# A change to a kernel

A Trainium2 kernel in Tile. Each change is traced through the code before it is run; then its result is given, and at the end why.

## The inputs

From the reference program:

~~~python
D_MODEL = 1024
BATCH = 1
SEQ = 512
DEPTH = 1
MLA_HEADS = 8
MLA_Q_RANK = 384
MLA_KV_RANK = 256
MLA_NOPE_DIM = 64
MLA_ROPE_DIM = 32
MLA_V_DIM = 64
MLA_QK_DIM = MLA_NOPE_DIM + MLA_ROPE_DIM
FOX_HEADS = 8
FOX_HEAD_DIM = 64
FOX_WIDTH = FOX_HEADS * FOX_HEAD_DIM
MIX_WIDTH = MLA_HEADS * MLA_V_DIM + FOX_WIDTH
ROPE_THETA = 10000.0
BLOCK_Q = 128
IN_SPLITS = (MLA_Q_RANK, MLA_KV_RANK, MLA_ROPE_DIM, FOX_WIDTH, FOX_WIDTH, FOX_WIDTH, FOX_HEADS)
IN_WIDTH = sum(IN_SPLITS)
PEER_HEADS = 8
N_KEYS = 128
N_EXPERTS = N_KEYS * N_KEYS
PEER_QDIM = 256
PEER_HALF = PEER_QDIM // 2
PEER_TOPK = 16
PEER_CHUNK = 64
EPS = 1e-6
kernel_name = "hybrid_mla_fox_peer_adaln_layer"
_drawn_inputs = setup_inputs
def setup_inputs(seed: int = 0) -> dict:
    key = jax.random.key(seed)
    ks = jax.random.split(key, 24)
    f32 = jnp.float32
    D = D_MODEL
    def nrm(k, shape, scale):
        return jax.random.normal(k, shape, f32) * scale
    def gain(k, n):
        return 1.0 + 0.02 * jax.random.normal(k, (n,), f32)
    x = jax.random.normal(ks[0], (BATCH, SEQ, D), f32)
    c = jax.random.normal(ks[1], (BATCH, D), f32)
    offset = jax.random.randint(ks[2], (BATCH, 1), 0, 1024, dtype=jnp.int32)
    positions = (offset + jnp.arange(SEQ, dtype=jnp.int32)[None, :]).astype(jnp.int32)
    return {
        "x": x,
        "c": c,
        "positions": positions,
        "w_ada": nrm(ks[3], (D, 6 * D), 0.5 * D ** -0.5),
        "b_ada": nrm(ks[4], (6 * D,), 0.01),
        "norm1_g": gain(ks[5], D),
        "w_in": nrm(ks[6], (D, IN_WIDTH), D ** -0.5),
        "mla_qa_g": gain(ks[7], MLA_Q_RANK),
        "mla_kva_g": gain(ks[8], MLA_KV_RANK),
        "w_uq": nrm(ks[9], (MLA_Q_RANK, MLA_HEADS * MLA_QK_DIM), MLA_Q_RANK ** -0.5),
        "w_ukv": nrm(ks[10], (MLA_KV_RANK, MLA_HEADS * (MLA_NOPE_DIM + MLA_V_DIM)), MLA_KV_RANK ** -0.5),
        "mla_q_g": gain(ks[11], MLA_QK_DIM),
        "mla_k_g": gain(ks[12], MLA_QK_DIM),
        "fox_q_g": gain(ks[13], FOX_HEAD_DIM),
        "fox_k_g": gain(ks[14], FOX_HEAD_DIM),
        "b_f": 2.0 + 0.5 * jax.random.normal(ks[15], (FOX_HEADS,), f32),
        "w_o": nrm(ks[16], (MIX_WIDTH, D), MIX_WIDTH ** -0.5),
        "norm2_g": gain(ks[17], D),
        "w_pq": nrm(ks[18], (D, PEER_HEADS * PEER_QDIM), D ** -0.5),
        "sub_keys": nrm(ks[19], (PEER_HEADS, 2, N_KEYS, PEER_HALF), PEER_HALF ** -0.5),
        "peer_u": nrm(ks[20], (N_EXPERTS, D), D ** -0.5),
        "peer_v": nrm(ks[21], (N_EXPERTS, D), PEER_HEADS ** -0.5),
    }
def setup_inputs(seed=0):
    import zlib
    import numpy as np
    out = dict(_drawn_inputs(seed))
    spreads = {}
    factors = {'b_ada': 5.929,
     'norm1_g': 8.0,
     'mla_qa_g': 8.0,
     'mla_kva_g': 8.0,
     'mla_q_g': 8.0,
     'mla_k_g': 8.0,
     'fox_q_g': 8.0,
     'fox_k_g': 8.0,
     'b_f': 4.512,
     'norm2_g': 6.703}
    for name, (base, spread) in spreads.items():
        noise = np.random.default_rng([zlib.crc32(name.encode()), seed]).standard_normal(out[name].shape)
        drawn = base * np.exp(spread * noise) if base else spread * noise
        out[name] = __import__('jax').numpy.asarray(drawn.astype(out[name].dtype))
    for name, factor in factors.items():
        out[name] = (out[name] * factor).astype(out[name].dtype)
    return out
~~~

## The kernel

This version passes the check below. Parts that the changes do not touch are left out, as marked.

~~~python
import math
from contextlib import ExitStack, nullcontext
import numpy as np
import concourse.bass as bass
import concourse.bacc as bacc
import concourse.tile as tile
from concourse import mybir
from concourse.bass_utils import run_bass_kernel_spmd
F32 = mybir.dt.float32
F32R = mybir.dt.float32r
F16 = mybir.dt.float16
I32 = mybir.dt.int32
U16 = mybir.dt.uint16
AF = mybir.ActivationFunctionType
OP = mybir.AluOpType
AX = mybir.AxisListType
PSUM = bass.MemoryType.PSUM
P = 128
S = 512
D = 1024
KD = D // P
NT = S // P
H = 8
QR, KVR, ND, RD, VD = 384, 256, 64, 32, 64
QK = ND + RD
FD = 64
EPS = 1e-6
NK = 128
TOPK = 16
NE = NK * NK
PAIRS = [(a, b) for a in range(TOPK) for b in range(TOPK) if (a + 1) * (b + 1) <= TOPK]
NP = len(PAIRS)
BIG = 1e30
SPARSE = 3
DENSE = [0, 1, 2]
ND_T = len(DENSE) * P
GT = 16
NG = ND_T // GT
GI = 8
GSCALE = 4096.0
OT = 8
EARLY = 15
AHEAD = 20
def pair_runs():
    runs, col, a = [], 0, 0
    while a < TOPK:
        nb = TOPK // (a + 1)
        a2 = a
        while a2 < TOPK and TOPK // (a2 + 1) == nb:
            a2 += 1
        runs.append((col, a, a2 - a, nb))
        col += (a2 - a) * nb
        a = a2
    return runs
def pipe(tasks, lag=1):
    live, tasks, n = [], iter(tasks), 0
    while True:
        t = next(tasks, None)
        if t is not None:
            live.append((n, t))
        elif not live:
            return
        for s, g in reversed(live):
            if (n - s) % lag == 0 and next(g, live) is live:
                live = [x for x in live if x[1] is not g]
        n += 1
        yield
class Layer:
    def __init__(self, ctx, tc, I, out):
        self.tc, self.nc, self.I, self.out = tc, tc.nc, I, out
        pool = lambda name, bufs=1, **k: ctx.enter_context(tc.tile_pool(name=name, bufs=bufs, **k))
        self.cp = pool("cp")
        self.g8p = pool("g8", 2)
        self.k3p = pool("k3", 6)
        self.k2p = pool("k2", 7)
        self.wk = pool("wk", 2)
        self.ps = pool("ps", 6, space=PSUM)
        self.ps2 = pool("ps2", 2, space=PSUM)
        self.dr = pool("dr", 1, space=bass.MemoryType.DRAM)
        self.ohp = pool("oh", 4)
        self.top = ctx.enter_context(ExitStack())
        self.k4p = self.top.enter_context(tc.tile_pool(name="k4", bufs=12))
        self.q4p = self.top.enter_context(tc.tile_pool(name="q4", bufs=8))
        self.w4p = self.top.enter_context(tc.tile_pool(name="w4", bufs=4))
        self.l4p = self.top.enter_context(tc.tile_pool(name="l4", bufs=4))
    def bank(self, shape=(P, 512), name="bank"):
        return self.ps.tile(list(shape), F32, name=name, tag="bank")
    def bank2(self):
        return self.ps2.tile([P, 512], F32, name="bank2", tag="bank2")
    def k4(self, shape, name, dt=F32):
        return self.k4p.tile(list(shape), dt, name=name, tag="k4")
    def q4(self, shape, name, dt=F32):
        return self.q4p.tile(list(shape), dt, name=name, tag="q4")
    def k3(self, shape, name, dt=F32):
        return self.k3p.tile(list(shape), dt, name=name, tag="k3")
    def k2(self, shape, name, dt=F32):
        return self.k2p.tile(list(shape), dt, name=name, tag="k2")
    def g8(self, shape, name):
        return self.g8p.tile(list(shape), F32, name=name, tag="g")
    def oh(self, shape, name, dt=F32):
        return self.ohp.tile(list(shape), dt, name=name, tag="oh")
    def o4(self, shape, name):
        return self.oh(shape, name, F32)
    def dn(self, shape, name, dt=F32, bufs=1):
        return self.dp.tile(list(shape), dt, name=name, tag=name, bufs=bufs)
    def w4(self, shape, name, dt=F32):
        return self.w4p.tile(list(shape), dt, name=name, tag="w4")
    def l4(self, shape, name, dt=F32):
        return self.l4p.tile(list(shape), dt, name=name, tag="l4")
    def w8(self, shape, name):
        return self.dn(shape, "w8", F32, 4)
    def sm(self, shape, name, dt=F32, bufs=None):
        return self.wk.tile(list(shape), dt, name=name, tag=name, **({"bufs": bufs} if bufs else {}))
    def rsqrt(self, out, ss, n, inv):
        g = self.nc.gpsimd
        t = self.sm([P, 16], "rst", bufs=4)[:, :n]
        g.tensor_scalar(t, ss, inv, EPS, op0=OP.mult, op1=OP.add)
        g.tensor_tensor(out=out, in0=t, in1=self.mhalf[:, :n], op=OP.pow)
    def transposes(self, srcs, evac, rows=P):
        for j0 in range(0, len(srcs), 4):
            n = min(4, len(srcs) - j0)
            pb = self.bank()
            for j in range(n):
                self.nc.tensor.transpose(pb[:rows, j * P:(j + 1) * P], srcs[j0 + j], self.ident)
            evac(j0, n, pb[:rows, :n * P].rearrange("p (n t) -> p n t", n=n))
    def ecopy(self, dst, src, i=0):
        if i % 2:
            self.nc.vector.tensor_copy(dst, src)
        else:
            self.nc.scalar.copy(dst, src)
    def into(self, dst, i=0):
        return lambda j, n, p: self.ecopy(dst[:, j:j + n, :], p, i + j // 4)
    def apart(self, dst, k0):
        def f(j, n, p):
            hi, lo = (t[:, k0 + j:k0 + j + n, :] for t in dst)
            self.nc.scalar.copy(hi, p)
            self.nc.vector.tensor_tensor(out=lo, in0=p, in1=hi, op=OP.subtract)
        return f
    def scaled(self, dst, a, b=None):
        def f(j, n, p):
            for q in range(n):
                d, s, x = dst(j + q), p[:, q, :], j + q
                if x % 2:
                    if b is None:
                        self.nc.vector.tensor_scalar(d, s, a[:, x:x + 1], None, op0=OP.mult)
                    else:
                        self.nc.vector.tensor_scalar(d, s, a[:, x:x + 1], b[:, x:x + 1], op0=OP.mult, op1=OP.add)
                else:
                    self.nc.scalar.activation(d, s, AF.Identity, scale=a[:, x:x + 1],
                                              bias=0.0 if b is None else b[:, x:x + 1])
        return f
    def mm(self, pb, lhs, rhs, kd):
        for k in range(kd):
            self.nc.tensor.matmul(pb, lhs(k), rhs(k), start=(k == 0), stop=(k == kd - 1))
    def setup(self):
        nc, cp, I = self.nc, self.cp, self.I
        v = nc.vector
        self.csb = cp.tile([P, KD], F32, name="csb")
        nc.sync.dma_start(self.csb, I["c"])
        self.cols = cp.tile([P, 6 * KD], F32, name="cols")
        nc.scalar.dma_start(self.cols, I["cols"])
        nc.scalar.activation(self.csb, self.csb, AF.Silu)
        self.x = [None] * NT
        self.wt = {}
        self.mods, self.last_load = {}, None
        self.mhalf = cp.tile([P, 16], F32, name="mhalf")
        v.memset(self.mhalf, -0.5)
        jp = self.k4([P, P], "jp")
        nc.gpsimd.iota(jp, pattern=[[1, P]], base=0, channel_multiplier=-1, allow_small_or_imprecise_dtypes=True)
        self.ident = cp.tile([P, P], F32, name="ident")
        v.tensor_scalar(self.ident, jp, 0.0, None, op0=OP.is_equal)
        self.tri = cp.tile([P, P], F32, name="tri")
        v.tensor_scalar(self.tri, jp, 0.0, None, op0=OP.is_ge)
        self.ones = cp.tile([P, P], F32, name="ones")
        v.memset(self.ones, 1.0)
        self.mask = cp.tile([P, S], F32, name="mask")
        v.memset(self.mask, 0.0)
        v.tensor_scalar(self.mask[:, S - P:], jp, 0.0, BIG, op0=OP.is_gt, op1=OP.mult)
    def tables(self):
        nc, cp, I = self.nc, self.cp, self.I
        v = nc.vector
        self.io = cp.tile([P, P], F32, name="io")
        nc.gpsimd.iota(self.io, pattern=[[1, P]], base=0, channel_multiplier=0, allow_small_or_imprecise_dtypes=True)
        self.io16 = cp.tile([P, NK, OT], F16, name="io16")
        v.tensor_copy(self.io16, self.io[:, :, None].to_broadcast([P, NK, OT]))
        self.qcol_a = cp.tile([QK, 1], F32, name="qcol_a")
        self.qcol_b = cp.tile([FD + 2, 1], F32, name="qcol_b")
        g = cp.tile([ND, 4], F32, name="gcols")
# ... lines 189 to 196 left out
        self.latg = cp.tile([P, 5], F32, name="latg")
        nc.scalar.dma_start(self.latg, I["lat_g"])
        self.bf = cp.tile([P, H], F32, name="bf")
        nc.scalar.dma_start(self.bf, I["b_f"].to_broadcast([P, H]))
        self.logf = [cp.tile([P, H], F32, name=f"logf{i}") for i in range(NT)]
        self.rope_tables()
    def rope_tables(self):
# ... lines 204 to 207 left out
        pos = cp.tile([P, NT], I32, name="pos")
        nc.scalar.dma_start(pos, I["pos"])
        frq = cp.tile([P, hf], F32, name="frq")
# ... lines 211 to 213 left out
        posf = cp.tile([P, NT], F32, name="posf")
# ... lines 215 to 237 left out
        for j, name in enumerate("qk"):
            g1 = rg[:, j * RD:j * RD + hf][:, None, :].to_broadcast([P, NT, hf])
            g2 = rg[:, j * RD + hf:(j + 1) * RD][:, None, :].to_broadcast([P, NT, hf])
            c = cp.tile([P, NT, RD], F32, name="rc_" + name)
            s = cp.tile([P, NT, RD], F32, name="rs_" + name)
            v.tensor_tensor(out=c[:, :, :hf], in0=cs, in1=g1, op=OP.mult)
            v.tensor_tensor(out=c[:, :, hf:], in0=cs, in1=g2, op=OP.mult)
            v.scalar_tensor_tensor(out=s[:, :, :hf], in0=sn, scalar=-1.0, in1=g2, op0=OP.mult, op1=OP.mult)
            v.tensor_tensor(out=s[:, :, hf:], in0=sn, in1=g1, op=OP.mult)
            self.rope[name] = (c, s)
    def load(self, out, in_):
        self.nc.sync.dma_start(out, in_)
    def wload(self, src, alloc):
        kd, n = src.shape[1:]
        step = max(1, (4 if alloc == self.g8 else 2) * 512 // n)
        parts = []
        for k in range(0, kd, step):
            w = alloc([P, min(step, kd - k), n], "w")
            with self.tc.issue_after(self.last_load.ins) if alloc == self.g8 else nullcontext():
                t = self.nc.sync.dma_start(w, src[:, k:min(kd, k + step), :])
            if alloc != self.g8:
                self.last_load = t
            parts.append(w)
        return lambda k: parts[k // step][:, k % step, :]
    def mod_sums(self, w, n=KD):
        v = self.nc.vector
        acc = self.k3([P, 512], "macc")
        v.tensor_scalar(acc, w(0), self.csb[:, 0:1], None, op0=OP.mult)
        for k in range(1, n):
            v.scalar_tensor_tensor(out=acc, in0=w(k), scalar=self.csb[:, k:k + 1], in1=acc, op0=OP.mult, op1=OP.add)
        return acc
    def mod_cols(self, j, name, bias, gain=None, n=KD, halves=(0, 1)):
        nc = self.nc
        t = self.mods[name]
        for half in halves:
            w = self.wload(self.I["w_ada"][j, half], self.g8 if n == KD else self.q4 if half == 0 else self.oh if gain is None else self.l4)
            acc = self.mod_sums(w, n)
            yield
            pb = self.bank2()
            cs = slice(half * 4, half * 4 + 4)
            for q in range(4):
                qs = slice(q * P, (q + 1) * P)
                for k in range(n, KD):
                    nc.tensor.matmul(pb[:, q:q + 1], w(k)[:, qs], self.csb[:, k:k + 1], start=(k == n), stop=False)
                nc.tensor.matmul(pb[:, q:q + 1], acc[:, qs], self.ones[:, 0:1], start=(n == KD), stop=True)
            nc.vector.tensor_tensor(out=t[:, cs], in0=pb[:, :4], in1=self.cols[:, bias * KD:][:, cs], op=OP.add)
            if gain is not None:
                nc.vector.scalar_tensor_tensor(out=t[:, cs], in0=t[:, cs], scalar=1.0,
                                               in1=self.cols[:, gain * KD:][:, cs], op0=OP.add, op1=OP.mult)
    def mod_row(self, j, name, row, new, alloc):
        nc = self.nc
        t = self.mods[name] = new([P, D], name)
        for half in range(2):
            c = slice(half * 512, (half + 1) * 512)
            b = self.k3([P, 512], name + "b")
            acc = self.mod_sums(self.wload(self.I["w_ada"][j, half], alloc))
            self.load(b, self.I["rows"][row:row + 1, c].to_broadcast([P, 512]))
            yield
            pb = self.bank2()
            nc.tensor.matmul(pb, self.ones, acc, start=True, stop=True)
            nc.vector.tensor_tensor(out=t[:, c], in0=pb, in1=b, op=OP.add)
    def normed_T(self, dst, x, a, b):
        nc = self.nc
        h = self.k4([P, D], "xn")
        ss, rstd = self.sm([P, 1], "nss"), self.sm([P, 1], "nrs")
        nc.scalar.activation(h, x, AF.Square, accum_out=ss)
        self.rsqrt(rstd, ss, 1, 1.0 / D)
        nc.vector.tensor_scalar(h, x, rstd, None, op0=OP.mult)
        yield
        self.transposes([h[:, k * P:(k + 1) * P] for k in range(KD)], self.scaled(dst, a, b))
    def weights(self, i, name, alloc):
        if (i // 2, name) not in self.wt:
            self.wt[i // 2, name] = self.wload(self.I[name], alloc)
        return self.wt[i // 2, name]
    def halves(self, i, name, src, engs, new=None):
        if (i // 2, name) not in self.wt:
            kd, n = src.shape[1:]
            his, los = [], []
            for k in range(0, kd, 2):
# ... lines 317 to 319 left out
                self.nc.scalar.copy(hi, w)
                engs[k // 2 % len(engs)].tensor_tensor(out=lo, in0=w, in1=hi, op=OP.subtract)
                his += [hi[:, x, :] for x in range(2)]
                los += [lo[:, x, :] for x in range(2)]
            self.wt[i // 2, name] = his.__getitem__, los.__getitem__
        return self.wt[i // 2, name]
    def mm3(self, pb, lhs, rhs, kd):
        pe = self.nc.tensor
        for k in range(kd):
            (lh, ll), (rh, rl) = (tuple(f(k) for f in t) for t in (lhs, rhs))
            pe.matmul(pb, lh, rh, start=(k == 0), stop=False)
            pe.matmul(pb, lh, rl, start=False, stop=False)
            pe.matmul(pb, ll, rh, start=False, stop=(k == kd - 1))
    def w_in(self, i, name):
        v, g = self.nc.vector, self.nc.gpsimd
        new = {"w_c0": self.oh, "w_c1": self.oh, "w_fq": self.k4, "w_fv": self.oh}.get(name) if i > 1 else None
        return self.halves(i, name, self.I[name], (g, g, v) if i > 1 else (v, g), new)
    def part(self, f, hl, engs):
        for q in range(0, KD, 4):
            hi, lo, src = (t[:, q:q + 4] for t in (*hl, f))
            self.nc.scalar.copy(hi, src)
            engs[q // 4].tensor_tensor(out=lo, in0=src, in1=hi, op=OP.subtract)
    def hidden(self, i, T):
        nc = self.nc
        x = self.k4([P, D], "x")
        self.load(x, self.I["x"][i * P:(i + 1) * P, :])
        f = x.rearrange("p (k t) -> p k t", k=KD)
        yield from self.normed_T(lambda k: f[:, k, :], x, self.mods["a1"], self.mods["b1"])
        T["hT"] = [self.k4([P, KD, P], "hT" + z, F32R) for z in "hl"]
        self.part(f, T["hT"], (nc.vector, nc.gpsimd))
    def times_h(self, pb, i, T, name):
        self.mm3(pb, [lambda k, z=z: T["hT"][z][:, k, :] for z in range(2)], self.w_in(i, name), KD)
    def latent_q(self, i, T):
        nc, v = self.nc, self.nc.vector
        pq = self.bank()
        self.times_h(pq[:, :QR], i, T, "w_c0")
        T["cl"] = cl = self.k3([P, QR + KVR], "cl")
        T["ssl"] = ss = self.sm([P, 3], "ssl", bufs=NT)
        rs = self.sm([P, 1], "rslq")
        nc.scalar.activation(cl[:, :QR], pq[:, :QR], AF.Square, accum_out=ss[:, 0:1], scale=QR ** -0.5)
        self.rsqrt(rs, ss[:, 0:1], 1, 1.0)
        v.tensor_scalar(cl[:, :QR], pq[:, :QR], rs, None, op0=OP.mult)
        yield
# ... lines 363 to 380 left out
    def forget(self, i, T):
# ... lines 382 to 398 left out
        for j in range(i + 1):
            nc.tensor.matmul(pb[:, :H], self.tri if j == i else self.ones, self.logf[j],
                             start=(j == 0), stop=(j == i))
        T["fcum"] = self.sm([P, H], "fcum", bufs=NT)
        v.tensor_copy(T["fcum"], pb[:, :H])
    def mla_tile(self, i, T):
# ... lines 405 to 408 left out
        HQ = H // 2
# ... lines 410 to 427 left out
        for a in range(2):
            hs = slice(a * HQ, (a + 1) * HQ)
            v.tensor_tensor(out=qa[:, hs], in0=q3[a], in1=rs[:, 0, hs][:, :, None].to_broadcast([P, HQ, QK]), op=OP.mult)
        v.tensor_tensor(out=ka[:, :, :ND], in0=k3, in1=rs[:, 1][:, :, None].to_broadcast([P, H, ND]), op=OP.mult)
# ... lines 432 to 452 left out
    def head_transposes(self, dst, src, rows, gain):
        def ev(j, n, p):
            if gain is None:
                self.nc.vector.tensor_copy(dst[:, j:j + n, :], p)
            else:
                self.nc.scalar.activation(dst[:, j:j + n, :], p, AF.Identity, scale=gain)
        self.transposes([src[:, h, :] for h in range(H)], ev, rows)
# ... lines 460 to 476 left out
    def fox_v(self, i, T):
        pb = self.bank()
        self.times_h(pb, i, T, "w_fv")
        T["V"] = self.q4([P, 2, H, VD], "V")
        self.nc.scalar.copy(T["V"][:, 1].rearrange("p h d -> p (h d)"), pb)
        yield
    def head(self, i, T, g, h):
        nc, v = self.nc, self.nc.vector
        n = (i + 1) * P
        Q, K = (("Qa", "Ka"), ("Qb", "Kb"))[g]
        A = T[i].setdefault("att", {})
# ... lines 488 to 491 left out
        for j in range(i + 1):
            nc.tensor.matmul(ps[:, j * P:(j + 1) * P], T[i][Q][:, h, :], T[j][K][:, h, :], start=True, stop=True)
        s = self.k2([P, S], "s")
        v.tensor_tensor_reduce(out=s[:, :n], in0=ps[:, :n], in1=self.mask[:, S - n:], op0=OP.add, op1=OP.min,
# ... lines 496 to 505 left out
        for j in range(i + 1):
            nc.tensor.matmul(po[:, p0:p0 + 2 * VD], pT[:, j, :], T[j]["V"][:, g, h // 2 * 2:h // 2 * 2 + 2, :],
                             start=(j == 0), stop=(j == i))
        if h % 4 < 3:
# ... lines 510 to 524 left out
    def heads(self, i, T):
        return [self.head(i, T, g, h) for g in (1, 0) for h in range(H)]
    def w_o(self, i, half):
        return self.halves(i, f"w_o{half}", self.I["w_o"][half], (self.nc.vector, self.nc.gpsimd))
    def out_proj(self, i, T, half):
        nc = self.nc
        if half == 0:
            self.x[i] = self.k4([P, D], "x1")
            self.load(self.x[i], self.I["x"][i * P:(i + 1) * P, :])
        w = self.w_o(i, half)
        if i == 2 and half == 0:
            self.mods["g1"] = self.k4([P, D], "g1")
            self.load(self.mods["g1"], self.g1d.to_broadcast([P, D]))
        cs = slice(half * 512, (half + 1) * 512)
        pb = self.bank()
        self.mm3(pb, [lambda k, z=z: T["oT"][z][:, k, :] for z in range(2)], w, KD)
        t = self.k2([P, 512], "og")
        nc.vector.tensor_tensor(out=t, in0=pb, in1=self.mods["g1"][:, cs], op=OP.mult)
        (nc.vector if half else nc.gpsimd).tensor_tensor(out=self.x[i][:, cs], in0=self.x[i][:, cs], in1=t, op=OP.add)
        if half == 1:
            nc.scalar.dma_start(self.xd[i], self.x[i])
        yield
    def w_pq(self, i, c):
        v, g = self.nc.vector, self.nc.gpsimd
        return self.halves(i, f"w_pq{c}", self.I["w_pq"][c], (v,) if c == 0 else (v, g))
    def queries(self, group, T, c):
        nc = self.nc
        n = len(group) * P
        G = T[group[0]]
        w = self.w_pq(group[0], c)
        h = [lambda k, z=z: G["h2"][z][k // 4][:, k % 4, :] for z in range(2)]
        keys = self.k2([P, 4, NK], "keys")
        self.load(keys, self.I["keys"][c])
        qT = (self.oh([P, 4, n], "qpT", F32) if group[0] == 0 else self.k4([P, 4, n], "qpT"))
        for j in range(4):
            pb = self.bank()
            self.mm3(pb[:, :n], [lambda k, z=z: w[z](k)[:, j * P:(j + 1) * P] for z in range(2)], h, KD)
            self.ecopy(qT[:, j, :], pb[:, :n], j)
            if j == 1 and c < 3:
                self.w_pq(group[0], c + 1)
            if j < 3:
                yield
        yield
        for a in range(len(group)):
            pb = self.bank()
            for j in range(4):
                nc.tensor.matmul(pb[:, j * NK:(j + 1) * NK], qT[:, j, a * P:(a + 1) * P], keys[:, j, :],
                                 start=True, stop=True)
            i = group[a]
            sc = T[i]["sc", c] = self.k2([P, 4, NK], "sc")
            nc.scalar.copy(sc.rearrange("p a b -> p (a b)"), pb)
    def best(self, i, T, c):
        if c == 0:
            T["tv"] = self.sm([P, H, 2, TOPK], "tv", bufs=2)
            T["ti"] = self.sm([P, H, 2, TOPK], "ti", U16, bufs=2)
        for j in range(4):
            s2 = self.sm([P, NK], "sc2", bufs=1)
            h, z = 2 * c + j // 2, j % 2
            self.top16(T["sc", c][:, j, :], s2, T["tv"][:, h, z], T["ti"][:, h, z])
    def choose(self, i, T, hh):
        if hh == 0:
            T["e"] = tuple(self.cp.tile([P, H, TOPK], dt, name=x + str(i)) for x, dt in (("ids", I32), ("gate", F32)))
            self.chosen[i] = tuple(t.rearrange("p h k -> p (h k)") for t in T["e"])
        hs = slice(4 * hh, 4 * hh + 4)
        yield from self.select(T["tv"][:, hs], T["ti"][:, hs], *(t[:, hs] for t in T["e"]))
    def hidden2(self, i, group, T):
        nc = self.nc
        if i == group[0]:
            new = self.q4 if i else self.k4
            T[i]["h2"] = [[new([P, KD // 2, len(group) * P], x, F32R) for _ in range(2)] for x in ("h2hi", "h2lo")]
        ts = slice(group.index(i) * P, (group.index(i) + 1) * P)
        f = self.x[i].rearrange("p (k t) -> p k t", k=KD)
        yield from self.normed_T(lambda k: f[:, k, :], self.x[i], self.mods["a2"], self.mods["b2"])
        for q in range(2):
            (hi, lo), src = (z[q][:, :, ts] for z in T[group[0]]["h2"]), f[:, 4 * q:4 * q + 4]
            nc.scalar.copy(hi, src)
            nc.gpsimd.tensor_tensor(out=lo, in0=src, in1=hi, op=OP.subtract)
            if i in DENSE:
                for z, h in enumerate((hi, lo)):
                    nc.scalar.dma_start(self.hd[z, :, 4 * q:4 * q + 4, DENSE.index(i) * P:][:, :, :P], h.bitcast(F32))
        if i == SPARSE:
            h2 = self.k4([P, KD, P], "h2")
            self.transposes([f[:, k, :] for k in range(KD)], self.into(h2))
            nc.scalar.dma_start(self.h2d, h2)
    def dense_h2(self):
        nc = self.nc
        self.top.close()
        self.dp = self.top.enter_context(self.tc.tile_pool(name="dense", bufs=1, reuse_waits="tile"))
        self.hhi, self.hlo = ([self.dn([P, KD // 2, ND_T], x + str(q), F32R) for q in range(2)] for x in ("hhi", "hlo"))
        self.us = {0: self.u_load(0)}
        for q in range(2):
            for z, hs in enumerate((self.hhi, self.hlo)):
                nc.gpsimd.dma_start(hs[q], self.hd[z, :, 4 * q:4 * q + 4])
    def top16(self, src, scratch, vals, idx):
        v = self.nc.vector
        v.max(out=vals[:, :8], in_=src)
        v.max_index(out=idx[:, :8], in_max=vals[:, :8], in_values=src)
        v.match_replace(out=scratch, in_to_replace=vals[:, :8], in_values=src, imm_value=-3e38)
        v.max(out=vals[:, 8:], in_=scratch)
        v.max_index(out=idx[:, 8:], in_max=vals[:, 8:], in_values=scratch)
    def select(self, tv, ti, ids, gate):
        nc = self.nc
        v, g = nc.vector, nc.gpsimd
        R = 4
        t1 = self.sm([P, R, 2, TOPK], "tif")
        v.tensor_copy(t1.rearrange("p r z k -> p (r z k)"), ti.rearrange("p h z k -> p (h z k)"))
        v.tensor_scalar(t1[:, :, 0, :], t1[:, :, 0, :], float(NK), None, op0=OP.mult)
        cand, cid = self.sm([P, R, NP], "cand"), self.sm([P, R, NP], "cid")
        for eng, src, dst in ((v, tv, cand), (g, t1, cid)):
# ... lines 634 to 640 left out
        yield
        ts, tp = self.sm([P, R, TOPK], "ts"), self.sm([P, R, TOPK], "tp", U16)
        tpf, idf = self.sm([P, R, TOPK], "tpf"), self.sm([P, R, TOPK], "idf")
        c2 = self.sm([P, NP], "c2")
        for r in range(R):
            self.top16(cand[:, r], c2, ts[:, r], tp[:, r])
        v.tensor_copy(tpf, tp)
        yield
        gs, tg = self.sm([P, R], "gs"), self.sm([P, R, TOPK], "tg")
        g.tensor_tensor(out=tg, in0=ts, in1=ts[:, :, 0:1].to_broadcast([P, R, TOPK]), op=OP.subtract)
        nc.scalar.activation(tg, tg, AF.Exp)
        for r in range(R):
# ... lines 653 to 659 left out
        g.tensor_tensor(out=gate, in0=tg, in1=gs[:, :, None].to_broadcast([P, R, TOPK]), op=OP.mult)
    def gate_matrix(self, i, ids, gate):
        nc = self.nc
        v = nc.vector
        e = self.k3([P, 3, P], "e")
        ei = self.sm([P, 2, P], "ei", I32, bufs=1)
        v.tensor_scalar(ei[:, 0], ids, 7, None, op0=OP.logical_shift_right)
        v.tensor_scalar(ei[:, 1], ids, NK - 1, None, op0=OP.bitwise_and)
        v.tensor_copy(e[:, :2], ei)
        nc.scalar.activation(e[:, 2], gate, AF.Copy, scale=GSCALE)
        eT = self.k3([P, 3, P], "eT")
        pb = self.bank2()
        for q in range(3):
            nc.tensor.transpose(pb[:, q * P:(q + 1) * P], e[:, q], self.ident)
        v.tensor_copy(eT.rearrange("p a b -> p (a b)"), pb[:, :3 * P])
        t0 = DENSE.index(i) * P
        e16 = self.sm([P, 4, P], "e16", F16, bufs=1)
        v.tensor_copy(e16[:, :3], eT[:, :3])
        v.tensor_tensor(out=e16[:, 3], in0=eT[:, 2], in1=e16[:, 2], op=OP.subtract)
        g16 = lambda t: t.rearrange("p (j t) -> p j t", t=OT)
        for c in range(P // GT):
            st = self.g8([P, NK, GT], "gst")
            for q in range(0, GT, OT):
                late = i == DENSE[-1] and q
                o12, hl = (self.dn([P, 2, NK, OT], y, F16, 2) if late else self.oh([P, 2, NK, OT], x, F16)
                           for x, y in (("o12", "vt"), ("ohl", "vhi")))
                bc = lambda z: e16[:, z, c * GT + q:c * GT + q + OT][:, None, :].to_broadcast([P, NK, OT])
                v.tensor_tensor(out=o12[:, 0], in0=self.io16, in1=bc(0), op=OP.is_equal)
                v.tensor_tensor(out=o12[:, 1], in0=self.io16, in1=bc(1), op=OP.is_equal)
                self.last_onehot = v.tensor_tensor(out=hl[:, 0], in0=o12[:, 0], in1=bc(2), op=OP.mult)
                nc.gpsimd.tensor_tensor(out=hl[:, 1], in0=o12[:, 0], in1=bc(3), op=OP.mult)
                for t4 in range(0, OT, 4):
                    pb = self.bank2()
                    for t in range(4):
                        for z in range(2):
                            nc.tensor.matmul(pb[:, t * P:(t + 1) * P], o12[:, 1, :, t4 + t], hl[:, z, :, t4 + t],
                                             start=(z == 0), stop=(z == 1))
                    nc.scalar.activation(st[:, :, q + t4:q + t4 + 4].rearrange("p i t -> p t i"),
                                         pb.rearrange("p (t i) -> p t i", t=4), AF.Copy, scale=1.0 / GSCALE)
                yield
            g = t0 // GT + c
            nc.scalar.dma_start(self.G[:, :, g].rearrange("b j i t -> j b i t"), st.rearrange("j (b i) t -> j b i t", i=GI))
    def gather(self, table, ids, k):
        t = self.oh([P, D], "gat", F32)
        self.nc.gpsimd.indirect_dma_start(out=t, out_offset=None, in_=self.I[table],
                                          in_offset=bass.IndirectOffsetOnAxis(ap=ids[:, k:k + 1], axis=0))
        return t
    def sparse_steps(self, i):
        nc = self.nc
        v = nc.vector
        n = H * TOPK
        ids, gate = self.chosen[i]
        a = self.cp.tile([P, n], F32, name="sact")
        w = self.cp.tile([P, n], F32, name="swgt")
        self.y = self.dn([P, D], "y")
        scr = self.k3([P, D], "scr", mybir.dt.bfloat16)
        h2 = self.dn([P, D], "h2")
        self.load(h2, self.h2d.rearrange("p k t -> p (k t)"))
        for b in range(0, n + TOPK, TOPK):
            for q in range(TOPK):
                if b < n:
                    k = b + q
                    u = self.gather("peer_u", ids, k)
                    v.tensor_tensor_reduce(out=scr, in0=u, in1=h2, op0=OP.mult, op1=OP.add, scale=1.0, scalar=0.0,
                                           accum_out=a[:, k:k + 1])
                    yield
                if b:
                    k = b - TOPK + q
                    t = self.gather("peer_v", ids, k)
                    if k == 0:
                        v.tensor_scalar(self.y, t, w[:, 0:1], None, op0=OP.mult)
                    else:
                        v.scalar_tensor_tensor(out=self.y, in0=t, scalar=w[:, k:k + 1], in1=self.y,
                                               op0=OP.mult, op1=OP.add)
                    yield
            if b < n:
                s = slice(b, b + TOPK)
                nc.scalar.activation(w[:, s], a[:, s], AF.Gelu_apprx_tanh)
                v.tensor_tensor(out=w[:, s], in0=w[:, s], in1=gate[:, s], op=OP.mult)
    def split(self, src, name, eng):
        nc = self.nc
        hi, lo = (self.dn(src.shape, name + x, F32R, 2) for x in ("hi", "lo"))
        nc.scalar.copy(hi, src)
        eng.tensor_tensor(out=lo, in0=src, in1=hi, op=OP.subtract)
        return hi, lo
    def dense(self):
        self.ge = {}
        self.acc = None
        self.dense_h2()
        u = AHEAD
        for b in range(AHEAD):
            self.dense_u(b)
            yield
        for b in range(NK):
            self.dense_v(b)
            if u < NK and (u < b + 3 or b % 3 == 2 and u < max(EARLY, b + 1) + 6):
                self.dense_u(u)
                u += 1
            yield
    def u_load(self, b):
        ut = self.dn([P, KD, P], "ut", bufs=2)
        self.load(ut, self.I["peer_uT"][b])
        return self.split(ut, "u", self.nc.gpsimd if 0 < b < 11 else self.nc.vector)
    def dense_u(self, b):
        nc = self.nc
        pe = nc.tensor
        uh, ul = self.us.pop(b) if b in self.us else self.u_load(b)
        pa = self.bank() if b < AHEAD else self.bank2()
        A = pa[:, :ND_T]
        for k in range(KD):
            hh, hl = self.hhi[k // 4][:, k % 4, :], self.hlo[k // 4][:, k % 4, :]
            pe.matmul(A, uh[:, k, :], hh, start=(k == 0), stop=False)
            pe.matmul(A, uh[:, k, :], hl, start=False, stop=False)
            pe.matmul(A, ul[:, k, :], hh, start=False, stop=(k == KD - 1))
        if b >= EARLY:
            self.ge[b] = self.k2([P, ND_T], "ge")
        else:
            if b % 5 == 0:
                self.geb = self.w8([P, 5, ND_T], "ge5")
            self.ge[b] = self.geb[:, b % 5]
        nc.scalar.activation(self.ge[b], A, AF.Gelu_apprx_tanh)
    def gates_in(self, n):
        self.gtn = [(self.w8 if n % 2 else self.g8)([P, NG // 2, GI, GT], "gt") for _ in range(2)]
        for z in range(2):
            self.load(self.gtn[z], self.G[n, :, z * (NG // 2):(z + 1) * (NG // 2)])
    def dense_v(self, b):
        nc, I = self.nc, self.I
        if b == 0:
            self.gates_in(0)
        if b % GI == 0:
            self.gt = self.gtn
        if b % GI == 4 and b + 4 < NK:
            self.gates_in(b // GI + 1)
        vt = self.dn([P, D], "vt", bufs=2)
        self.load(vt, I["peer_v"][b * P:(b + 1) * P, :])
        vh, vl = self.split(vt, "v", nc.gpsimd if b < 10 else nc.vector)
        w = self.ge.pop(b)
        grp = lambda t: t.rearrange("p (z g t) -> p z g t", z=2, t=GT)
        for z in range(2):
            nc.vector.tensor_tensor(out=grp(w)[:, z], in0=grp(w)[:, z], in1=self.gt[z][:, :, b % GI, :], op=OP.mult)
        whl = self.k3([P, 2, ND_T], "whl", F32R)
        wh, wl = whl[:, 0], whl[:, 1]
        nc.scalar.copy(wh, w)
        nc.vector.tensor_tensor(out=wl, in0=w, in1=wh, op=OP.subtract)
        if self.acc is None:
            self.acc = [[self.bank(name="acc") for _ in range(2)] for _ in DENSE]
        for t in range(len(DENSE)):
            ts = slice(t * P, (t + 1) * P)
            for w, v in ((wh, vh), (wh, vl), (wl, vh)):
                for half in range(2):
                    nc.tensor.matmul(self.acc[t][half], w[:, ts], v[:, half * 512:(half + 1) * 512],
                                     start=(b == 0 and w is wh and v is vh), stop=(b == NK - 1 and w is wl))
    def finish(self, i, parts, g2):
        nc = self.nc
        y, x = self.oh([P, D], "fy", F32), self.dn([P, D], "uv"[i % 2] + "t", bufs=2)
        self.load(x, self.xd[i])
        for half, p in enumerate(parts):
            cs = slice(half * 512, (half + 1) * 512)
            nc.vector.tensor_tensor(out=y[:, cs], in0=p, in1=g2[:, cs], op=OP.mult)
            (nc.vector if half else nc.gpsimd).tensor_tensor(out=y[:, cs], in0=y[:, cs], in1=x[:, cs], op=OP.add)
            nc.scalar.dma_start(self.out[i * P:(i + 1) * P, cs], y[:, cs])
    def build(self):
        nc = self.nc
        self.setup()
        T = [{} for _ in range(NT)]
        self.hd = self.dr.tile([2, P, KD, ND_T], F32, name="hd")
        self.G = self.dr.tile([NK // GI, P, NG, GI, GT], F32, name="G")
        self.h2d = self.dr.tile([P, KD, P], F32, name="h2d")
        self.g1d = self.dr.tile([1, D], F32, name="g1d")
        self.xd = [self.dr.tile([P, D], F32, name=f"xd{i}") for i in range(NT)]
        self.chosen = {}
        def run(g):
            for _ in g:
                pass
        def base(group):
            each = lambda f, *a: [f(i, T[i], *a) for i in group]
            return (each(self.latent_q) + each(self.latent_k) + each(self.fox_qk, 0) + each(self.fox_qk, 1)
                    + each(self.fox_v) + each(self.mla_tile))
        def hiddens(group):
            return [self.hidden(i, T[i]) for i in group]
        def outs(group):
            return [self.out_proj(i, T[i], half) for half in range(2) for i in group]
        def seconds(group):
            return [self.hidden2(i, group, T) for i in group]
        def prep(f, *a):
            f(*a)
            yield
        def scores(group):
            for i in range(4):
                yield self.queries(group, T, i)
        def seq(*gs):
            for g in gs:
                yield from g
        def weave(main, fill, n, skip=0, every=1, rest=True):
            for m, _ in enumerate(main):
                if m >= skip and (m - skip) % every == 0:
                    for _ in range(n):
                        next(fill, None)
            if rest:
                run(fill)
        def spread(g, n):
            for _ in g:
                for _ in range(n):
                    yield
        def idle(n):
            for _ in range(n):
                yield
        def top(i, c):
            self.best(i, T[i], c)
            yield
        def pick(i, hh):
            yield from self.choose(i, T[i], hh)
        def behind(g):
            while True:
                with self.tc.issue_after(self.last_onehot.ins):
                    if next(g, g) is g:
                        return
                yield
        def gates(i):
            yield from self.gate_matrix(i, *self.chosen[i])
        def spill():
            nc.sync.dma_start(self.g1d, self.mods["g1"][0:1, :])
            yield
        h0, h1 = hiddens([0, 1])
        for x in ("a1", "b1", "a2", "b2"):
            self.mods[x] = self.cp.tile([P, KD], F32, name=x)
        m = [f for half in range(2) for f in (self.mod_cols(0, "b1", 0, None, 7, (half,)),
                                              self.mod_cols(1, "a1", 1, 4, 7, (half,)))]
        for g in (m[0], h0, h1, m[1], m[0], m[2], m[1], m[3], m[2], m[3], h0, h1):
            next(g, None)
        self.tables()
        weave(pipe(base([0, 1]) + self.heads(0, T) + self.heads(1, T), 3),
              spread(seq(self.mod_row(2, "g1", 0, self.k4, self.g8), spill(), self.mod_cols(3, "b2", 2), self.mod_cols(4, "a2", 3, 5), idle(0)), 2), 1, 8)
        b23, o01 = base([2, 3]), outs([0, 1])
        run(pipe(o01[:3] + hiddens([2, 3]) + o01[3:] + seconds([0, 1]) + b23[:4] + [prep(self.w_pq, 0, 0)], 3))
        weave(seq(*scores([0, 1])), seq(top(0, 0), top(1, 0), idle(2), top(0, 1), top(1, 1), pick(0, 0), top(0, 2)), 1, 5)
        fill = seq(top(1, 2), top(0, 3), pick(0, 1), top(1, 3), gates(0), pick(1, 0), pick(1, 1), gates(1))
        weave(pipe(b23[4:] + self.heads(2, T) + self.heads(3, T), 2), fill, 1)
        run(pipe(outs([2, 3]) + [prep(self.w_pq, 2, 0)] + seconds([2, 3]), 2))
        weave(seq(*scores([2, 3])), seq(top(2, 0), top(3, 0), idle(2), top(2, 1), top(3, 1), pick(2, 0), top(2, 2)), 1, 5)
        dense = self.dense()
        next(dense)
        weave(seq(top(2, 3), pick(2, 1)), dense, 1, 0, 1, False)
        for _ in range(4):
            next(dense)
        weave(gates(2), dense, 1, 1, 2, False)
        sparse = seq(top(3, 2), top(3, 3), behind(pick(3, 0)), behind(pick(3, 1)), self.sparse_steps(SPARSE))
        g2 = spread(self.mod_row(5, "g2", 1, self.o4, self.o4), 5)
        for n, _ in enumerate(dense):
            for _ in range(1 if n < 16 else 3 if n % 2 else 2):
                next(sparse, None)
            if n > NK - 12:
                next(g2, None)
        run(sparse)
        run(g2)
        g2 = self.mods["g2"]
        self.finish(SPARSE, [self.y[:, :512], self.y[:, 512:]], g2)
        for t, i in enumerate(DENSE):
            self.finish(i, self.acc[t], g2)
def layout(x, c, positions, w_ada, b_ada, norm1_g, w_in, mla_qa_g, mla_kva_g, w_uq, w_ukv, mla_q_g, mla_k_g,
           fox_q_g, fox_k_g, b_f, w_o, norm2_g, w_pq, sub_keys, peer_u, peer_v):
    A = np.ascontiguousarray
    a = lambda t: np.asarray(t)
    kp = lambda w: A(a(w).reshape(-1, P, w.shape[-1]).transpose(1, 0, 2))
    w_in = a(w_in)
    b = np.cumsum([0, QR, KVR, RD, H * FD, H * FD, H * FD, H])
    part = [w_in[:, b[j]:b[j + 1]] for j in range(7)]
    cols = lambda w, n: A(a(w).reshape(KD, P, -1, n).transpose(2, 1, 0, 3))
    kv = a(w_ukv).reshape(KVR, H, 2, ND).transpose(0, 2, 1, 3).reshape(KVR, 2 * H * ND)
    ba = a(b_ada).reshape(6, D)
    return {
        "x": A(a(x).reshape(S, D)),
        "c": A(a(c).reshape(KD, P).T),
        "pos": A(a(positions).astype(np.int32, copy=False).reshape(NT, P).T),
        "cols": A(np.concatenate([ba[0], ba[1], ba[3], ba[4], a(norm1_g), a(norm2_g)]).reshape(-1, P).T),
        "rows": A(ba[[2, 5]]),
        "w_ada": A(a(w_ada).reshape(KD, P, 6, 2, 512).transpose(2, 3, 1, 0, 4)),
        "w_c0": kp(part[0]),
        "w_c1": kp(np.concatenate([part[1], part[2], part[6]], axis=1)),
        "w_fq": kp(part[3]), "w_fk": kp(part[4]), "w_fv": kp(part[5]),
        "lat_g": A(np.concatenate([a(mla_qa_g), a(mla_kva_g)]).reshape(5, P).T),
        "w_uq": kp(a(w_uq)), "w_ukv": kp(kv),
        "gcols": A(np.stack([a(mla_q_g)[:ND], a(mla_k_g)[:ND], a(fox_q_g), a(fox_k_g)], axis=1)),
        "rope_g": A(np.concatenate([a(mla_q_g)[ND:], a(mla_k_g)[ND:]]).reshape(1, -1)),
        "inv_freq": (10000.0 ** (-np.arange(0, RD, 2, dtype=np.float32) / RD)).astype(np.float32).reshape(1, -1),
        "b_f": A(a(b_f).reshape(1, -1)),
        "w_o": cols(w_o, 512), "w_pq": cols(w_pq, 512),
        "keys": A(a(sub_keys).reshape(4, 4, NK, P).transpose(0, 3, 1, 2)),
        "peer_u": A(a(peer_u)), "peer_v": A(a(peer_v)),
        "peer_uT": A(a(peer_u).reshape(NK, NK, KD, P).transpose(0, 3, 2, 1)),
    }
def kernel(**inputs):
    arrays = layout(**inputs)
    nc = bacc.Bacc("TRN2", target_bir_lowering=False, num_devices=1)
    I = {n: nc.dram_tensor("in_" + n, v.shape, mybir.dt.from_np(v.dtype), kind="ExternalInput").ap()
         for n, v in arrays.items()}
    out = nc.dram_tensor("out_0", (S, D), F32, kind="ExternalOutput").ap()
    with tile.TileContext(nc, schedule_with_timeline_sim=True) as tc, ExitStack() as ctx:
        Layer(ctx, tc, I, out).build()
    r = run_bass_kernel_spmd(nc, [{"in_" + n: v for n, v in arrays.items()}], core_ids=[0])
    return r.results[0]["out_0"].reshape(1, S, D)
~~~

## The check

Each version is built for the chip and then run in the instruction-level simulator with its race detector on. The run must end, and the outputs must be finite and agree with the reference within bounds. A version can fail by a data race, a semaphore race, a deadlock, NaN or inf, wrong values, a read of memory that it has not written, or a refusal by the build. The simulator fills memory that was never written with NaN and refuses most reads of bytes that still belong to an earlier tile. Tile gives a tile its slot at its first write; tiles of one tag take their slots in the order in which the code first writes them, while other ready work may be reordered; a deadlock over slots is found when the kernel is built.

## Change 1, to the kernel above

~~~diff
--- before.py
+++ after.py
@@ -41,6 +41,7 @@
 OT = 8
 EARLY = 15
 AHEAD = 20
+G2_FROM = 112
 def pair_runs():
     runs, col, a = [], 0, 0
     while a < TOPK:
@@ -744,14 +745,22 @@
         return hi, lo
     def dense(self):
         self.ge = {}
-        self.acc = None
+        self.acc, self.vs = None, {}
         self.dense_h2()
         u = AHEAD
         for b in range(AHEAD):
             self.dense_u(b)
             yield
         for b in range(NK):
-            self.dense_v(b)
+            self.v_in(b)
+            if b < NK - 2:
+                for t in range(len(DENSE)):
+                    self.v_mm(b, t)
+            elif b == NK - 1:
+                for t in range(len(DENSE)):
+                    self.v_mm(b - 1, t)
+                    self.v_mm(b, t)
+                    self.finish(DENSE[t], self.acc[t], self.mods["g2"])
             if u < NK and (u < b + 3 or b % 3 == 2 and u < max(EARLY, b + 1) + 6):
                 self.dense_u(u)
                 u += 1
@@ -782,7 +791,7 @@
         self.gtn = [(self.w8 if n % 2 else self.g8)([P, NG // 2, GI, GT], "gt") for _ in range(2)]
         for z in range(2):
             self.load(self.gtn[z], self.G[n, :, z * (NG // 2):(z + 1) * (NG // 2)])
-    def dense_v(self, b):
+    def v_in(self, b):
         nc, I = self.nc, self.I
         if b == 0:
             self.gates_in(0)
@@ -803,12 +812,13 @@
         nc.vector.tensor_tensor(out=wl, in0=w, in1=wh, op=OP.subtract)
         if self.acc is None:
             self.acc = [[self.bank(name="acc") for _ in range(2)] for _ in DENSE]
-        for t in range(len(DENSE)):
-            ts = slice(t * P, (t + 1) * P)
-            for w, v in ((wh, vh), (wh, vl), (wl, vh)):
-                for half in range(2):
-                    nc.tensor.matmul(self.acc[t][half], w[:, ts], v[:, half * 512:(half + 1) * 512],
-                                     start=(b == 0 and w is wh and v is vh), stop=(b == NK - 1 and w is wl))
+        self.vs[b] = (wh, vh), (wh, vl), (wl, vh)
+    def v_mm(self, b, t):
+        ts = slice(t * P, (t + 1) * P)
+        for n, (w, v) in enumerate(self.vs[b]):
+            for half in range(2):
+                self.nc.tensor.matmul(self.acc[t][half], w[:, ts], v[:, half * 512:(half + 1) * 512],
+                                      start=(b == n == 0), stop=(b == NK - 1 and n == 2))
     def finish(self, i, parts, g2):
         nc = self.nc
         y, x = self.oh([P, D], "fy", F32), self.dn([P, D], "uv"[i % 2] + "t", bufs=2)
@@ -818,6 +828,9 @@
             nc.vector.tensor_tensor(out=y[:, cs], in0=p, in1=g2[:, cs], op=OP.mult)
             (nc.vector if half else nc.gpsimd).tensor_tensor(out=y[:, cs], in0=y[:, cs], in1=x[:, cs], op=OP.add)
             nc.scalar.dma_start(self.out[i * P:(i + 1) * P, cs], y[:, cs])
+    def finish_sparse(self):
+        self.finish(SPARSE, [self.y[:, :512], self.y[:, 512:]], self.mods["g2"])
+        yield
     def build(self):
         nc = self.nc
         self.setup()
@@ -905,17 +918,15 @@
         weave(gates(2), dense, 1, 1, 2, False)
         sparse = seq(top(3, 2), top(3, 3), behind(pick(3, 0)), behind(pick(3, 1)), self.sparse_steps(SPARSE))
         g2 = spread(self.mod_row(5, "g2", 1, self.o4, self.o4), 5)
+        sparse = seq(sparse, self.finish_sparse())
         for n, _ in enumerate(dense):
             for _ in range(1 if n < 16 else 3 if n % 2 else 2):
                 next(sparse, None)
-            if n > NK - 12:
+            if n >= G2_FROM:
                 next(g2, None)
-        run(sparse)
-        run(g2)
-        g2 = self.mods["g2"]
-        self.finish(SPARSE, [self.y[:, :512], self.y[:, 512:]], g2)
-        for t, i in enumerate(DENSE):
-            self.finish(i, self.acc[t], g2)
+            if n == NK - 4:
+                run(g2)
+                run(sparse)
 def layout(x, c, positions, w_ada, b_ada, norm1_g, w_in, mla_qa_g, mla_kva_g, w_uq, w_ukv, mla_q_g, mla_k_g,
            fox_q_g, fox_k_g, b_f, w_o, norm2_g, w_pq, sub_keys, peer_u, peer_v):
     A = np.ascontiguousarray
~~~

### Trace

1. The hunks in order.
 - `G2_FROM = 112` is a new loop threshold.
 - `dense` gains `self.vs`, replaces `dense_v` by `v_in`/`v_mm`, delays block 126's matmuls to trip 127, and calls `finish` for the three dense tiles there (tags `oh`, `ut`, `vt`; the six `acc` banks).
 - `v_in` stores its operand pairs (`whl` in tag `k3`, `vhi`, `vlo`) in `self.vs[b]`; `v_mm` issues the matmuls for one `t`.
 - `finish_sparse` wraps the sparse `finish`, reading `self.y` and `self.mods["g2"]`.
 - The final loop of `build` appends `finish_sparse` to `sparse`, starts `g2` at n >= 112, runs both out at n == 124, and drops the tail after the loop.

2. Matmul flags. `start=(b == n == 0)` holds only for block 0's first pair, for both halves, as `w is wh and v is vh` did. `stop=(b == NK - 1 and n == 2)` marks the `(wl, vh)` pair of block 127, as before. Each of the 3 x 2 accumulators is a whole [128, 512] fp32 tile, 2 KiB per partition, so one bank each. The Trainium skill's PSUM page says a `first_mm` matmul clears the bits of its own bank over the quadrants it writes; no two accumulators share a bank. Trips 0, 60 and 125 issue `v_mm(b, 0..2)`; trip 126 issues none; trip 127 issues 126 then 127 for each t. Every block is summed once.

3. Do the held operands of block 126 run out of slots? `split` uses `self.dn(..., 2)`, so `vhi` and `vlo` have two slots: 126 and 127 fill them and nothing later takes those tags. `k3` has 6 slots: two `whl`, `scr`, and at most a `macc` and a `g2b` with room over. `v_in(127)` needs no result of the delayed matmuls. That ordering has no cycle.

4. Dense `finish` in trip 127. It is traced after all matmuls of its t, and it reads two banks that later matmuls of other t do not touch. `fy` takes an `oh` slot, of which `g2` holds one of four. The `x` loads take `ut` and `vt`, 4096 bytes per partition, the size of those tags' tiles. GpSimd's add has `y` and `x`, both SBUF, so no PSUM operand reaches it; the PSUM product is on VectorE with a single PSUM input.

5. Who writes `g2`, and when? `mod_row` does `t = self.mods[name] = new([P, D], name)` at its first step, which only creates the tile. The writes are `tensor_tensor(out=t[:, c], in0=pb, in1=b, op=OP.add)`, after the `yield` of each half. `spread(..., 5)` gives five yields per inner yield. Hence with one `next(g2)` per trip from n = 112:
 - n = 112: tile created, half 0 loads and `mod_sums`.
 - n = 113 to 116: nothing issued.
 - n = 117: half 0 of `t` written, half 1 loads and sums.
 - n = 122: half 1 of `t` written.
 Thus `mods["g2"]` exists as a name from n = 112, but has no writer until 117 and is complete only at 122.

6. When does `finish_sparse` run? It is not tied to n == 124: it runs as soon as `sparse_steps` is exhausted. Count the yields ahead of it. `top(3, 2)` and `top(3, 3)` give 2. Each `pick` shows two `yield`s in `select`, and `behind` passes each on: 4. `sparse_steps` runs b = 0, 16, ..., 128: the u branch yields in 8 of the 9 trips, 8 x 16 = 128, and the y branch also 128, total 256. By the printed yields the sum is 262, so the 263rd `next(sparse)` enters `finish_sparse`.

7. Supply of `next(sparse)`. For n = 0 to 15 there are 16. From n = 16 an even n gives 2, an odd n gives 3, so 5 per pair. n = 16 to 113 is 49 pairs, 245, total 261. The two at n = 114 are the 262nd and 263rd. So, by the printed yields, `finish(SPARSE, ...)` is traced at n = 114, three trips before the first write of `g2`, and `mods["g2"]` is already in the dictionary, so no KeyError stops it.

8. Could left-out yields in `select` move that past the writes? Lines 634 to 640 and 653 to 659 are not printed. Within a trip `next(sparse)` comes before `next(g2)`, so n must be at least 123. Trips 115 to 122 supply 3+2+3+2+3+2+3+2 = 20 further steps, so at least 20 more yields would be needed, ten per `pick`. One extra yield per row r would add 8 in all, making the 271st step the one, which is the third at n = 117 and still ahead of the write. The printed lines show no extra yield.

9. Does `run(g2)` before `run(sparse)` at n == 124 close it? Those lines order the two only if `sparse` is still unfinished then. By step 7 it is exhausted ten trips earlier, so `run(sparse)` finds nothing. In the removed tail, `run(g2)` preceded every `finish`; that ordering went with it.

10. Consequence. `finish` issues `tensor_tensor(out=y[:, cs], in0=p, in1=g2[:, cs], op=OP.mult)` on a tile with no earlier writer in the traced program. Tile's dependency tracking sees a read with no producer, and orders the later `mod_row` write after it, not before. The slot, in tag `oh`, was last used by weight parts or gathers. The read therefore meets bytes that are unwritten for this tile or belong to an earlier one.

11. Remaining places. `self.y` is set and fully accumulated before `finish_sparse`, since the last `scalar_tensor_tensor` precedes it in trace order. The sparse `x` load from `xd[3]` follows its store long before. The dense finishes at b = 127 come after n = 122, so their `g2` is complete.

12. Weighing. Slots, banks and flags hold. The one fault is the sparse output's read of `g2`, at about n = 114 by the printed yields, against writes at 117 and 122; it follows from trace order, hence on every schedule. The expected failure is a read of memory not written for that tile, possibly surfacing already as a refusal by the build.

Verdict before the run: it reads memory that it has not written, or goes out of bounds (chance of passing: 8 in 100).

### Result

The version read memory that it had not written, or went out of bounds.

~~~text
RuntimeError: Attempt to read data for sbuf tensor g2_15865 (id: 2230) accessed memory that's potentially conflicting with
  - gat_16182 (line 102, 
~~~

## Trying a fix

Steps 5, 7 and 10 found it: `g2_15865` is the tile named at n = 112 but unwritten at n = 114, and `gat_16182` a gather sharing its `oh` tag; the message is cut after `line 102,`. The repair must trace `finish_sparse` after `run(g2)`.

~~~diff
--- before.py
+++ after.py
@@ -919,5 +919,4 @@
         sparse = seq(top(3, 2), top(3, 3), behind(pick(3, 0)), behind(pick(3, 1)), self.sparse_steps(SPARSE))
         g2 = spread(self.mod_row(5, "g2", 1, self.o4, self.o4), 5)
-        sparse = seq(sparse, self.finish_sparse())
         for n, _ in enumerate(dense):
             for _ in range(1 if n < 16 else 3 if n % 2 else 2):
@@ -927,5 +926,5 @@
             if n == NK - 4:
                 run(g2)
-                run(sparse)
+                run(seq(sparse, self.finish_sparse()))
 def layout(x, c, positions, w_ada, b_ada, norm1_g, w_in, mla_qa_g, mla_kva_g, w_uq, w_ukv, mla_q_g, mla_k_g,
            fox_q_g, fox_k_g, b_f, w_o, norm2_g, w_pq, sub_keys, peer_u, peer_v):
~~~

At n = 124 `run(g2)` has traced both writes of `g2` before any `finish` reads it, whatever number of yields `select` holds. Block 127 is traced at n = 131, so the dense finishes still come later. The sparse `x` now takes a `vt` slot, and `fy` one of three free `oh` slots; neither closes a cycle. A remaining risk is the earlier overlap of `g2` weights with gathers in `oh`. Chance of passing: 88 in 100.

The patched version passed the check.

The pass confirms that tracing the sparse `finish` after `run(g2)` removes the refused read. The patch cures the fault and adds no more order than the data needs, except that the sparse `finish` is now always traced at n = 124, though both writes of `g2` are traced by n = 122. The two hunks were tested only together. The forecast's n = 131 for block 127 counts only the printed yields of `select`. Its "before any `finish` reads it, whatever number of yields `select` holds" is therefore too wide: it holds for the sparse `finish` alone. `pick(2, 1)` advances `dense` once per yield of `select`, so more yields there would trace block 127 and the dense finishes at an earlier n. The patched version was not run on a chip.

## Why change 1 failed

The deciding rule is that a write must be traced before the read that needs it: Tile draws its dependencies from the code's order, so a multiply traced ahead of `mod_row`'s additions gets no edge from them. Before the change, `run(g2)` in the tail came ahead of every `finish`. A chip (not run) would be harmed too: the code orders no `g2` write before the multiply.

The trace in hindsight. Steps 5 to 7 decided it, and their counts hold for the printed yields.

Step 8 is false in one number: "at least 20 more yields would be needed, ten per `pick`". The running total is 263 after n = 114 and 283 after n = 122, so 20 extra yields still put `finish` at n = 122, before that trip's `next(g2)`. It takes 21. By the printed yields, step 9's "exhausted ten trips earlier" is off by one: `finish` is traced at n = 114, but `finish_sparse` yields after it, so the generator ends at n = 115, nine trips before 124.

Steps 6 to 8, and step 11 for the dense finishes, lean on unprinted lines of `select`; the failing run shows that these do not save the read, and the patched version no longer depends on their number for the order of `g2` and the sparse `finish`.

Step 12 left open a refusal by the build; the message reports a refused read instead. On step 10's slot "last used by weight parts or gathers", the message names a gather; it does not show which tile last used the slot.

To carry over. When a consumer is appended to a generator that a loop advances at its own rate, count the yields to the trip where it is traced and compare that with the trips where the other generator writes its operand. A later `run(...)` of the two in the right order helps only if the consumer has not already run.
